# A change to a kernel

A Trainium2 kernel in Tile. Each change is traced through the code before it is run; then its result is given, and at the end why.

## The inputs

From the reference program:

~~~python
D_MODEL = 1024
BATCH = 1
SEQ = 512
DEPTH = 2
N_A = DEPTH // 2
N_B = DEPTH - N_A
D_FF = 2816
LRU_WIDTH = D_MODEL
LRU_BLOCKS = 4
LRU_BW = LRU_WIDTH // LRU_BLOCKS
CONV_W = 4
LRU_C = 8.0
N_HEADS = 16
HEAD_DIM = 64
D_ATTN = N_HEADS * HEAD_DIM
Q_BLOCK = 128
EPS = 1e-6
kernel_name = "yoco_rglru_stickbreaking_macaron"
_drawn_inputs = setup_inputs
def setup_inputs(seed: int = 0) -> dict:
    key = jax.random.key(seed)
    keys = jax.random.split(key, 32)
    counter = [0]
    f32 = jnp.float32
    def nk():
        k = keys[counter[0]]
        counter[0] += 1
        return k
    def w(shape, fan_in, scale=1.0):
        return jax.random.normal(nk(), shape, f32) * (scale * fan_in ** -0.5)
    def gain(shape):
        return 1.0 + 0.02 * jax.random.normal(nk(), shape, f32)
    def bias(shape):
        return 0.02 * jax.random.normal(nk(), shape, f32)
    a0 = jax.random.uniform(nk(), (N_A, LRU_WIDTH), f32, 0.9, 0.999)
    return {
        "x": jax.random.normal(nk(), (BATCH, SEQ, D_MODEL), f32),
        "ffn1_norm": gain((DEPTH, D_MODEL)),
        "ffn1_w13": w((DEPTH, D_MODEL, 2 * D_FF), D_MODEL),
        "ffn1_w2": w((DEPTH, D_FF, D_MODEL), D_FF, 0.5),
        "mix_norm": gain((DEPTH, D_MODEL)),
        "a_w_in": w((N_A, D_MODEL, 2 * LRU_WIDTH), D_MODEL),
        "a_conv_w": w((N_A, CONV_W, LRU_WIDTH), CONV_W),
        "a_conv_b": bias((N_A, LRU_WIDTH)),
        "a_w_r": w((N_A, LRU_BLOCKS, LRU_BW, LRU_BW), LRU_BW),
        "a_b_r": bias((N_A, LRU_WIDTH)),
        "a_w_i": w((N_A, LRU_BLOCKS, LRU_BW, LRU_BW), LRU_BW),
        "a_b_i": bias((N_A, LRU_WIDTH)),
        "a_lambda": jnp.log(a0) - jnp.log1p(-a0),
        "a_w_out": w((N_A, LRU_WIDTH, D_MODEL), LRU_WIDTH),
        "kv_norm": gain((D_MODEL,)),
        "w_kv": w((D_MODEL, 2 * D_ATTN), D_MODEL),
        "k_norm": gain((HEAD_DIM,)),
        "b_w_q": w((N_B, D_MODEL, D_ATTN), D_MODEL),
        "q_norm": gain((N_B, HEAD_DIM)),
        "b_w_o": w((N_B, D_ATTN, D_MODEL), D_ATTN),
        "ffn2_norm": gain((DEPTH, D_MODEL)),
        "ffn2_w13": w((DEPTH, D_MODEL, 2 * D_FF), D_MODEL),
        "ffn2_w2": w((DEPTH, D_FF, D_MODEL), D_FF, 0.5),
    }
def setup_inputs(seed=0):
    import zlib
    import numpy as np
    out = dict(_drawn_inputs(seed))
    spreads = {}
    factors = {'ffn1_norm': 8.0,
     'mix_norm': 4.568,
     'a_b_r': 8.0,
     'a_b_i': 8.0,
     'kv_norm': 14.266,
     'k_norm': 8.0,
     'q_norm': 23.911,
     'ffn2_norm': 8.0,
     'a_conv_b': 2.9}
    for name, (base, spread) in spreads.items():
        noise = np.random.default_rng([zlib.crc32(name.encode()), seed]).standard_normal(out[name].shape)
        drawn = base * np.exp(spread * noise) if base else spread * noise
        out[name] = __import__('jax').numpy.asarray(drawn.astype(out[name].dtype))
    for name, factor in factors.items():
        out[name] = (out[name] * factor).astype(out[name].dtype)
    return out
~~~

## The kernel

This version passes the check below.

~~~python
from contextlib import ExitStack
import concourse.bass as bass
import concourse.tile as tile
from concourse import mybir
from concourse._compat import with_exitstack
F32 = mybir.dt.float32
F32R = mybir.dt.float32r
AF = mybir.ActivationFunctionType
ALU = mybir.AluOpType
P = 128
S = 512
D = 1024
KT = D // P
DFF = 2816
FT = DFF // P
THIRDS = ((0, 8), (8, 16), (16, 22))
NH = 16
HD = 64
NPAIR = NH // 2
NCH = S // P
NBLK = 4
EPS = 1e-6
LRU_C = 8.0
G_FFN1, G_MIX, G_FFN2, G_KV = (0, 32), (8, 40), (16, 48), 24
C_CONVW, C_CONVB, C_BR, C_BI, C_LAM, C_KG, C_QG, NPRM = 56, 88, 96, 104, 112, 120, 121, 122
class Weights:
    def __init__(self, nc, pool, plan, ahead):
        self.nc, self.pool, self.plan, self.ahead = nc, pool, plan, ahead
        self.ready, self.at = [], 0
    def _emit(self, j):
        key, src, cols, hi_eng, lo_eng = self.plan[j]
        nc = self.nc
        raw = self.pool.tile([P, 1024], F32, tag="w_raw", name=f"wr{j}")
        hi = self.pool.tile([P, 1024], F32R, tag="w_hi", name=f"wh{j}")
        lo = self.pool.tile([P, 1024], F32R, tag="w_lo", name=f"wl{j}")
        nc.sync.dma_start(raw[:, :cols], src)
        if hi_eng == "act":
            nc.scalar.copy(out=hi[:, :cols], in_=raw[:, :cols])
        else:
            nc.gpsimd.tensor_scalar(out=hi[:, :cols], in0=raw[:, :cols], scalar1=1.0, scalar2=0.0, op0=ALU.mult, op1=ALU.add)
        eng = nc.vector if lo_eng == "dve" else nc.gpsimd
        eng.tensor_tensor(out=lo[:, :cols], in0=raw[:, :cols], in1=hi[:, :cols].bitcast(F32), op=ALU.subtract)
        self.ready.append((key, hi, lo))
    def get(self, key):
        while len(self.ready) < min(len(self.plan), self.at + 1 + self.ahead):
            self._emit(len(self.ready))
        k, hi, lo = self.ready[self.at]
        assert k == key, (k, key)
        self.ready[self.at] = None
        self.at += 1
        return hi, lo
@with_exitstack
def trunk(ctx, tc, a, out):
    nc = tc.nc
    PSUM, DRAM = bass.MemoryType.PSUM, bass.MemoryType.DRAM
    cp = ctx.enter_context(tc.tile_pool(name="cp", bufs=1))
    xp = ctx.enter_context(tc.tile_pool(name="xp", bufs=8))
    hp = ctx.enter_context(tc.tile_pool(name="hp", bufs=8))
    wp = ctx.enter_context(tc.tile_pool(name="wp", bufs=3))
    tp = ctx.enter_context(tc.tile_pool(name="tp", bufs=2))
    pp = ctx.enter_context(tc.tile_pool(name="pp", bufs=8, space=PSUM))
    dp = ctx.enter_context(tc.tile_pool(name="dp", bufs=8, space=DRAM))
    def psum(name):
        return pp.tile([P, S], F32, tag="ps", name=name)
    def temp(tag, name, dt=F32, bufs=2, shape=None):
        return tp.tile(shape or [P, S], dt, tag=tag, name=name, bufs=bufs)
    def mm(o, l, r, start, stop):
        nc.tensor.matmul(o, l, r, start=start, stop=stop, skip_group_check=True)
    prm = cp.tile([P, NPRM], F32, name="prm")
    nc.scalar.dma_start(prm, a["prm"])
    epsc = cp.tile([P, 1], F32, name="epsc")
    nc.vector.memset(epsc, EPS)
    onesf = cp.tile([P, P], F32, name="onesf")
    nc.vector.memset(onesf, 1.0)
    cf = cp.tile([P, P], F32, name="cf")
    def sel(name, cmp, sign, val):
        t = cp.tile([P, P], F32R, name=name)
        nc.gpsimd.affine_select(out=cf, in_=onesf, compare_op=cmp, fill=0.0, base=0, pattern=[[-sign, P]], channel_multiplier=sign)
        nc.vector.tensor_scalar(out=t, in0=cf, scalar1=val, scalar2=None, op0=ALU.mult)
        return t
    ntri = sel("ntri", ALU.is_ge, 1, -1.0)
    ident = sel("ident", ALU.is_equal, 1, 1.0)
    nones = cp.tile([P, P], F32R, name="nones")
    nc.vector.tensor_scalar(out=nones, in0=onesf, scalar1=-1.0, scalar2=None, op0=ALU.mult)
    blk = cp.tile([P, P], F32, name="blk")
    nc.vector.memset(blk, 0.0)
    nc.vector.memset(blk[0:HD, 0:HD], 1.0)
    nc.vector.memset(blk[HD:P, HD:P], 1.0)
    mask2 = cp.tile([P, 2, P], F32R, name="mask2")
    mask0 = cp.tile([P, 2, P], F32R, name="mask0")
    nc.vector.memset(cf, 0.0)
    nc.gpsimd.affine_select(out=cf, in_=cf, compare_op=ALU.is_gt, fill=-1e30, base=0, pattern=[[1, P]], channel_multiplier=-1)
    nc.vector.tensor_copy(mask2[:, 0], cf)
    nc.vector.tensor_copy(mask2[:, 1], cf)
    nc.vector.tensor_copy(mask0[:, 0], cf)
    nc.vector.memset(mask0[:, 1].bitcast(F32), 0.0)
    def small(name):
        return cp.tile([P, KT], F32, name=name)
    lam = prm[:, C_LAM:C_LAM + KT]
    c4, cm8, le, ls, lq, lt = (small(n) for n in ("c4", "cm8", "le", "ls", "lq", "lt"))
    nc.scalar.activation(out=le, in_=lam, func=AF.Abs)
    nc.scalar.activation(out=le, in_=le, func=AF.Exp, scale=-1.0)
    nc.vector.tensor_scalar(out=lt, in0=le, scalar1=2.0, scalar2=None, op0=ALU.add)
    nc.vector.reciprocal(out=lt, in_=lt)
    nc.vector.tensor_tensor(out=ls, in0=le, in1=lt, op=ALU.mult)
    nc.vector.tensor_tensor(out=lq, in0=ls, in1=ls, op=ALU.mult)
    nc.vector.tensor_scalar(out=lt, in0=lq, scalar1=1.0 / 15, scalar2=1.0 / 13, op0=ALU.mult, op1=ALU.add)
    for n in (11, 9, 7, 5, 3, 1):
        nc.vector.tensor_tensor(out=lt, in0=lt, in1=lq, op=ALU.mult)
        nc.vector.tensor_scalar(out=lt, in0=lt, scalar1=1.0 / n, scalar2=None, op0=ALU.add)
    nc.vector.tensor_tensor(out=lt, in0=lt, in1=ls, op=ALU.mult)
    nc.vector.tensor_scalar(out=ls, in0=lam, scalar1=-1.0, scalar2=0.0, op0=ALU.mult, op1=ALU.max)
    nc.vector.scalar_tensor_tensor(out=lt, in0=lt, scalar=2.0, in1=ls, op0=ALU.mult, op1=ALU.add)
    nc.vector.tensor_scalar(out=c4, in0=lt, scalar1=LRU_C / 2, scalar2=None, op0=ALU.mult)
    nc.vector.tensor_scalar(out=cm8, in0=lt, scalar1=-LRU_C, scalar2=None, op0=ALU.mult)
    kg, qg = cp.tile([P, 1], F32, name="kg"), cp.tile([P, 1], F32, name="qg")
    nc.vector.tensor_scalar(out=kg, in0=prm[:, C_KG:C_KG + 1], scalar1=-1.0 / (2 * HD), scalar2=None, op0=ALU.mult)
    nc.vector.tensor_scalar(out=qg, in0=prm[:, C_QG:C_QG + 1], scalar1=-1.0 / (2 * HD * HD ** 0.5), scalar2=None, op0=ALU.mult)
    plan = []
    def plan_w(key, src, hi="act", lo="dve", cols=1024):
        plan.append((key, src, cols, hi, lo))
    def plan_ffn(n, l):
        for lo, hi in THIRDS:
            for i in range(lo, hi):
                plan_w((n, l, "g", i), a[f"{n}_w13"][l, i])
                plan_w((n, l, "u", i), a[f"{n}_w13"][l, FT + i])
            for m in range(KT):
                plan_w((n, l, "d", lo, m), a[f"{n}_w2"][l, m, :, lo * P:hi * P], cols=(hi - lo) * P)
    plan_ffn("ffn1", 0)
    for m in range(KT):
        plan_w(("rec", m), a["w_in"][KT + m])
        if m % 2 == 1 and m > 1:
            plan_w(("ri", m // 2 - 1), a["w_ri"][m // 2 - 1])
    plan_w(("gate", 0), a["w_in"][0])
    plan_w(("ri", NBLK - 1), a["w_ri"][NBLK - 1])
    for m in range(1, KT):
        plan_w(("gate", m), a["w_in"][m])
    for m in range(KT):
        plan_w(("wout", m), a["w_out"][m])
    plan_ffn("ffn2", 0)
    for p in range(NPAIR):
        plan_w(("k", p), a["w_k"][p])
    for g in range(2):
        for c in range(4):
            plan_w(("v", g, c), a["w_v"][g, c])
    plan_ffn("ffn1", 1)
    for p in range(NPAIR):
        plan_w(("q", p), a["w_q"][p])
    for m in range(KT):
        plan_w(("wo", m), a["w_o"][m])
    plan_ffn("ffn2", 1)
    W = Weights(nc, wp, plan, 2)
    def gain(idx, kt):
        return prm[:, idx + kt:idx + kt + 1]
    def steps(ps, wt, ht, n=KT):
        hi, lo = wt
        todo = []
        for j in range(n):
            ws = slice(j * P, (j + 1) * P)
            xh, xl = ht[j]
            todo += [(hi[:, ws], xh, j == 0, False), (hi[:, ws], xl, False, False), (lo[:, ws], xh, False, j == n - 1)]
        return [lambda t=t: mm(ps, *t) for t in todo]
    def product(ps, wt, ht, n=KT):
        for f in steps(ps, wt, ht, n):
            f()
    def product2(pa, wa, pb, wb, ht, n=KT):
        fa, fb = steps(pa, wa, ht, n), steps(pb, wb, ht, n)
        c = 3 * (n - 1)
        for f in fa[:c] + fb[:c] + fa[c:] + fb[c:]:
            f()
    class Norm:
        def __init__(self, name):
            self.name, self.acc = name, None
        def add(self, m, xt, dests):
            sq = temp("sq", f"sq_{self.name}{m}")
            nc.scalar.activation(out=sq, in_=xt, func=AF.Square)
            if m == 0:
                self.acc = temp("acc", f"acc_{self.name}", bufs=1)
                nc.vector.tensor_copy(self.acc, sq)
            else:
                nc.vector.tensor_tensor(out=self.acc, in0=self.acc, in1=sq, op=ALU.add)
            for g, tag, lst in dests:
                lst.append(split_gain(xt, gain(g, m), tag, f"{self.name}{tag}{m}"))
        def rstd(self):
            ps = psum(f"ss_{self.name}")
            nc.tensor.matmul(ps, onesf, self.acc, start=True, stop=True)
            y = temp("rs", f"rs_{self.name}", bufs=2)
            t = temp("sq", f"rt_{self.name}")
            nc.scalar.preload_act_table_set("natural_log_exp_and_others")
            nc.scalar.activation(out=y, in_=ps, func=AF.Ln, scale=1.0 / D, bias=epsc)
            nc.scalar.activation(out=y, in_=y, func=AF.Exp, scale=-0.5)
            nc.scalar.activation(out=t, in_=y, func=AF.Square)
            nc.vector.scalar_tensor_tensor(out=t, in0=ps, scalar=D * EPS, in1=t, op0=ALU.add, op1=ALU.mult)
            nc.vector.scalar_tensor_tensor(out=y, in0=t, scalar=-3.0 * D, in1=y, op0=ALU.add, op1=ALU.mult)
            nc.vector.tensor_scalar(out=y, in0=y, scalar1=-0.5 / D, scalar2=None, op0=ALU.mult)
            return y
    def split_gain(xt, g, tag, name):
        hi = hp.tile([P, S], F32R, tag=tag + "h", name=name + "h")
        lo = hp.tile([P, S], F32R, tag=tag + "l", name=name + "l")
        nc.scalar.activation(out=hi, in_=xt, func=AF.Identity, scale=g)
        nc.vector.scalar_tensor_tensor(out=lo, in0=xt, scalar=g, in1=hi.bitcast(F32), op0=ALU.mult, op1=ALU.subtract)
        return hi, lo
    def split(xt, tag, name):
        hi = hp.tile([P, S], F32R, tag=tag + "h", name=name + "h")
        lo = hp.tile([P, S], F32R, tag=tag + "l", name=name + "l")
        nc.scalar.copy(out=hi, in_=xt)
        nc.vector.tensor_tensor(out=lo, in0=xt, in1=hi.bitcast(F32), op=ALU.subtract)
        return hi, lo
    def ffn(n, l, ht, rs, after):
        r = None
        for lo_t, hi_t in THIRDS:
            act = []
            for i in range(lo_t, hi_t):
                pg, pu = psum(f"pg{n}{l}{i}"), psum(f"pu{n}{l}{i}")
                wg = W.get((n, l, "g", i))
                if i == lo_t:
                    product2(pg, wg, pu, W.get((n, l, "u", i)), ht)
                else:
                    product(pg, wg, ht)
                    product(pu, W.get((n, l, "u", i)), ht)
                if r is None:
                    r = rs()
                tg, tu = temp("t0", f"tg{n}{l}{i}"), temp("t1", f"tu{n}{l}{i}")
                nc.vector.tensor_tensor(out=tg, in0=pg, in1=r, op=ALU.mult)
                nc.scalar.activation(out=tg, in_=tg, func=AF.Silu)
                nc.vector.tensor_tensor(out=tu, in0=pu, in1=r, op=ALU.mult)
                nc.vector.tensor_tensor(out=tu, in0=tu, in1=tg, op=ALU.mult)
                act.append(split(tu, "c", f"a{n}{l}{i}"))
            for m in range(KT):
                pd = psum(f"pd{n}{l}{lo_t}{m}")
                product(pd, W.get((n, l, "d", lo_t, m)), act, hi_t - lo_t)
                nc.vector.scalar_tensor_tensor(out=x[m], in0=pd, scalar=0.5, in1=x[m], op0=ALU.mult, op1=ALU.add)
                if hi_t == FT:
                    after(m, x[m])
    x = [xp.tile([P, S], F32, tag="x", name=f"x{m}") for m in range(KT)]
    n0 = Norm("n0")
    h = []
    for m in range(KT):
        (nc.scalar if m % 2 else nc.sync).dma_start(x[m], a["x"][:, m])
    for m in range(KT):
        n0.add(m, x[m], [(G_FFN1[0], "a", h)])
    n1, h1 = Norm("n1"), []
    ffn("ffn1", 0, h, n0.rstd, lambda m, t: n1.add(m, t, [(G_MIX[0], "a", h1)]))
    r1 = None
    xc, xcs, hs = {}, {}, {}
    def recurrent(m):
        nonlocal r1
        ps = psum(f"rec{m}")
        product(ps, W.get(("rec", m)), h1)
        if r1 is None:
            r1 = n1.rstd()
        rec = temp("rec", f"rect{m}", shape=[P, S + 3])
        nc.gpsimd.memset(rec[:, 0:3], 0.0)
        nc.vector.tensor_tensor(out=rec[:, 3:], in0=ps, in1=r1, op=ALU.mult)
        xc[m] = hp.tile([P, S], F32, tag="bh", name=f"xc{m}")
        nc.scalar.activation(out=xc[m], in_=rec[:, 3:], func=AF.Identity, scale=gain(C_CONVW + 3 * KT, m), bias=gain(C_CONVB, m))
        for k in range(3):
            nc.vector.scalar_tensor_tensor(out=xc[m], in0=rec[:, k:k + S], scalar=gain(C_CONVW + k * KT, m), in1=xc[m], op0=ALU.mult, op1=ALU.add)
        xcs[m] = split(xc[m], "c", f"xc{m}")
    def gates(b):
        hi, lo = W.get(("ri", b))
        wv = [t.rearrange("p (g k c) -> p g k c", g=2, k=2) for t in (hi, lo)]
        ri = {}
        for m in (2 * b, 2 * b + 1):
            for g in range(2):
                ps = psum(f"ri{m}{g}")
                ms = slice((m % 2) * P, (m % 2) * P + P)
                for k in range(2):
                    xh, xl = xcs[2 * b + k]
                    mm(ps, wv[0][:, g, k, ms], xh, k == 0, False)
                    mm(ps, wv[0][:, g, k, ms], xl, False, False)
                    mm(ps, wv[1][:, g, k, ms], xh, False, k == 1)
                t = temp("g", f"g{g}_{m}", bufs=8)
                nc.scalar.activation(out=t, in_=ps, func=AF.Sigmoid, bias=gain((C_BR, C_BI)[g], m))
                ri[m, g] = t
        for m in (2 * b, 2 * b + 1):
            r, i = ri[m, 0], ri[m, 1]
            a0 = temp("t2", f"a0_{m}")
            s = temp("t3", f"s_{m}")
            nc.scalar.activation(out=a0, in_=r, func=AF.Exp, scale=cm8[:, m:m + 1])
            nc.scalar.activation(out=r, in_=r, func=AF.Tanh, scale=c4[:, m:m + 1])
            nc.vector.tensor_scalar(out=a0, in0=a0, scalar1=1.0, scalar2=None, op0=ALU.add)
            nc.vector.scalar_tensor_tensor(out=s, in0=r, scalar=1.0, in1=a0, op0=ALU.add, op1=ALU.mult)
            nc.vector.scalar_tensor_tensor(out=s, in0=s, scalar=-4.0, in1=a0, op0=ALU.add, op1=ALU.mult)
            nc.gpsimd.tensor_scalar(out=a0, in0=s, scalar1=-0.5, scalar2=-1.0, op0=ALU.mult, op1=ALU.add)
            nc.gpsimd.tensor_tensor(out=i, in0=i, in1=xc[m], op=ALU.mult)
            ri[m] = (r, i, a0, s)
        for m in (2 * b, 2 * b + 1):
            r, i, a0, s = ri[m]
            nc.scalar.activation(out=r, in_=r, func=AF.Sqrt)
            nc.vector.scalar_tensor_tensor(out=s, in0=r, scalar=-0.5, in1=s, op0=ALU.mult, op1=ALU.mult)
            nc.vector.tensor_tensor(out=i, in0=i, in1=s, op=ALU.mult)
            hs[m] = hp.tile([P, S], F32, tag="bl", name=f"hs{m}")
            nc.vector.tensor_tensor_scan(out=hs[m], data0=a0, data1=i, initial=0.0, op0=ALU.mult, op1=ALU.add)
    for m in range(KT):
        recurrent(m)
        if m % 2 == 1 and m > 1:
            gates(m // 2 - 1)
    ys = []
    gp0 = psum("gate0")
    product(gp0, W.get(("gate", 0)), h1)
    gates(NBLK - 1)
    for m in range(KT):
        if m == 0:
            ps = gp0
        else:
            ps = psum(f"gate{m}")
            product(ps, W.get(("gate", m)), h1)
        t = temp("t0", f"gt{m}")
        nc.vector.tensor_tensor(out=t, in0=ps, in1=r1, op=ALU.mult)
        nc.scalar.activation(out=t, in_=t, func=AF.Gelu_apprx_tanh)
        nc.vector.tensor_tensor(out=t, in0=t, in1=hs[m], op=ALU.mult)
        ys.append(split(t, "c", f"y{m}"))
    n2, h2 = Norm("n2"), []
    for m in range(KT):
        ps = psum(f"wout{m}")
        product(ps, W.get(("wout", m)), ys)
        nc.vector.tensor_tensor(out=x[m], in0=ps, in1=x[m], op=ALU.add)
        n2.add(m, x[m], [(G_FFN2[0], "a", h2)])
    n3, h3, hkv = Norm("n3"), [], []
    ffn("ffn2", 0, h2, n2.rstd, lambda m, t: n3.add(m, t, [(G_KV, "b", hkv), (G_FFN1[1], "a", h3)]))
    r3 = None
    def head_norm(ps, r, g, name, dst):
        kx, t = temp("t0", "kx" + name), temp("t2", "t" + name)
        nc.vector.tensor_tensor(out=kx, in0=ps, in1=r, op=ALU.mult)
        nc.scalar.activation(out=t, in_=kx, func=AF.Square)
        yield
        ss = psum("hs" + name)
        y = temp("t1", "y" + name)
        nc.tensor.matmul(ss, blk, t, start=True, stop=True)
        nc.scalar.activation(out=y, in_=ss, func=AF.Ln, scale=1.0 / HD, bias=epsc)
        nc.scalar.activation(out=y, in_=y, func=AF.Exp, scale=-0.5)
        nc.scalar.activation(out=t, in_=y, func=AF.Square)
        nc.vector.scalar_tensor_tensor(out=t, in0=ss, scalar=HD * EPS, in1=t, op0=ALU.add, op1=ALU.mult)
        nc.vector.scalar_tensor_tensor(out=y, in0=t, scalar=-3.0 * HD, in1=y, op0=ALU.add, op1=ALU.mult)
        nc.vector.scalar_tensor_tensor(out=y, in0=kx, scalar=g, in1=y, op0=ALU.mult, op1=ALU.mult)
        hi, lo = temp("t3", "kh" + name, F32R), temp("t4", "kl" + name, F32R)
        nc.gpsimd.tensor_scalar(out=hi, in0=y, scalar1=1.0, scalar2=0.0, op0=ALU.mult, op1=ALU.add)
        nc.vector.tensor_tensor(out=lo, in0=y, in1=hi.bitcast(F32), op=ALU.subtract)
        for j, t in enumerate((hi, lo)):
            for e in range(2):
                nc.sync.dma_start(dst[e, j], t[e * HD:(e + 1) * HD].bitcast(F32))
    def run(g):
        if g is not None:
            next(g, None)
    kd, vd = [], []
    pend = None
    for p in range(NPAIR):
        ps = psum(f"k{p}")
        product(ps, W.get(("k", p)), hkv)
        if r3 is None:
            r3 = n3.rstd()
            sc = psum("ssc")
            for s in range(NCH):
                nc.tensor.matmul(sc[:, 2 * s:2 * s + 2], n3.acc[:, s * P:(s + 1) * P], onesf[:, 0:2], start=True, stop=True)
            rc, rt = cp.tile([P, 2 * NCH], F32, name="rc"), cp.tile([P, 2 * NCH], F32, name="rct")
            scv = sc[:, 0:2 * NCH]
            nc.scalar.activation(out=rc, in_=scv, func=AF.Ln, scale=1.0 / D, bias=epsc)
            nc.scalar.activation(out=rc, in_=rc, func=AF.Exp, scale=-0.5)
            nc.scalar.activation(out=rt, in_=rc, func=AF.Square)
            nc.vector.scalar_tensor_tensor(out=rt, in0=scv, scalar=D * EPS, in1=rt, op0=ALU.add, op1=ALU.mult)
            nc.vector.scalar_tensor_tensor(out=rc, in0=rt, scalar=-3.0 * D, in1=rc, op0=ALU.add, op1=ALU.mult)
            nc.vector.tensor_scalar(out=rc, in0=rc, scalar1=-0.5 / D, scalar2=None, op0=ALU.mult)
        run(pend)
        kd.append(dp.tile([2, 2, HD, S], F32, tag="kd", name=f"kd{p}"))
        pend = head_norm(ps, r3, kg, f"k{p}", kd[p])
        run(pend)
    for g in range(2):
        pv = [psum(f"v{g}{s}") for s in range(NCH)]
        for c in range(4):
            hi, lo = W.get(("v", g, c))
            for s in range(NCH):
                ss = slice(s * P, (s + 1) * P)
                for k in range(2):
                    xh, xl = hkv[2 * c + k]
                    ks = slice(k * S, (k + 1) * S)
                    mm(pv[s], xh[:, ss], hi[:, ks], c == 0 and k == 0, False)
                    mm(pv[s], xh[:, ss], lo[:, ks], False, False)
                    mm(pv[s], xl[:, ss], hi[:, ks], False, c == 3 and k == 1)
            if c == 1:
                run(pend)
                pend = None
        vt = [dp.tile([2, P, NCH, P], F32, tag="vd", name=f"vd{g}{j}") for j in range(4)]
        for s in range(NCH):
            hi, lo = temp("t3", f"vh{g}{s}", F32R), temp("t4", f"vl{g}{s}", F32R)
            nc.scalar.activation(out=hi, in_=pv[s], func=AF.Identity, scale=rc[:, 2 * s:2 * s + 1])
            nc.vector.scalar_tensor_tensor(out=lo, in0=pv[s], scalar=rc[:, 2 * s:2 * s + 1], in1=hi.bitcast(F32), op0=ALU.mult, op1=ALU.subtract)
            for j in range(4):
                for e, t in enumerate((hi, lo)):
                    nc.sync.dma_start(vt[j][e, :, s, :], t[:, j * P:(j + 1) * P].bitcast(F32))
        vd += vt
    n4, h4 = Norm("n4"), []
    ffn("ffn1", 1, h3, lambda: r3, lambda m, t: n4.add(m, t, [(G_MIX[1], "a", h4)]))
    r4 = None
    qd = [dp.tile([2, 2, HD, S], F32, tag="qd", name=f"qd{p}") for p in range(NPAIR)]
    os_ = []
    UNITS = ((3, (0, 1)), (2, (0, 1)), (1, (0,)), (1, (1,)), (0, (0,)), (0, (1,)))
    NU = len(UNITS)
    def load_pair(p):
        qq = {}
        kk = []
        for e in range(2):
            for j in range(2):
                t = hp.tile([P, S], F32R, tag="ch", name=f"qp{p}{e}{j}")
                for d in range(2):
                    nc.sync.dma_start(t[d * HD:(d + 1) * HD].bitcast(F32), qd[p][e, j])
                qq[e, j] = t
            t = hp.tile([P, S], F32R, tag="cl", name=f"kp{p}{e}")
            nc.sync.dma_start(t.bitcast(F32), kd[p][e].rearrange("a d t -> (a d) t"))
            kk.append(t)
        vv = []
        for e in range(2):
            t = hp.tile([P, NCH, P], F32R, tag="cl", name=f"vp{p}{e}")
            nc.sync.dma_start(t.bitcast(F32), vd[p][e])
            vv.append(t)
        return qq, kk, vv
    class Unit:
        def __init__(self, pair, u):
            self.pair, (self.i, self.es) = pair, UNITS[u]
            self.t0 = self.i * P
            self.ne = len(self.es)
            self.wide = max(S - self.t0, 2 * P)
            self.pad = self.wide - (S - self.t0)
            self.nm = f"{pair.p}_{u}"
        def view(self, t):
            return t[:, 0:self.ne * self.wide].rearrange("p (e t) -> p e t", e=self.ne)
        def two(self, src, hi, lo):
            pad = self.pad
            if pad:
                nc.gpsimd.memset(hi[:, :, 0:pad].bitcast(F32), 0.0)
                nc.gpsimd.memset(lo[:, :, 0:pad].bitcast(F32), 0.0)
            nc.gpsimd.tensor_scalar(out=hi[:, :, pad:], in0=src, scalar1=1.0, scalar2=0.0, op0=ALU.mult, op1=ALU.add)
            nc.vector.tensor_tensor(out=lo[:, :, pad:], in0=src, in1=hi[:, :, pad:].bitcast(F32), op=ALU.subtract)
        def scores(self):
            pr, pad, nm = self.pair, self.pad, self.nm
            self.z = zv = self.view(psum("z" + nm))
            ks, ts = slice(self.t0, self.t0 + P), slice(S - self.wide, S)
            for j, e in enumerate(self.es):
                mm(zv[:, j], pr.k[e][:, ks], pr.q[e, 0][:, ts], j == 0, False)
                mm(zv[:, j], pr.k[e][:, ks], pr.q[e, 1][:, ts], False, False)
            if self.ne == 2:
                mm(zv[:, :, pad:pad + P], ident, mask2, False, False)
            else:
                mm(zv[:, 0, 0:2 * P], ident, mask0.rearrange("p a b -> p (a b)"), False, False)
            zz = zv[:, :, pad:]
            ee = self.view(temp("t0", "E" + nm))[:, :, pad:]
            ss = self.view(temp("t1", "sp" + nm))[:, :, pad:]
            self.sph = self.view(hp.tile([P, S], F32R, tag="bl", name="sph" + nm))
            self.spl = self.view(temp("g", "spl" + nm, F32R, bufs=8))
            nc.scalar.activation(out=ee, in_=zz, func=AF.Abs)
            nc.scalar.activation(out=ee, in_=ee, func=AF.Exp, scale=-1.0)
            nc.scalar.activation(out=ee, in_=ee, func=AF.Ln, bias=1.0)
            nc.vector.scalar_tensor_tensor(out=ss, in0=zz, scalar=0.0, in1=ee, op0=ALU.max, op1=ALU.add)
            self.two(ss, self.sph, self.spl)
        def weights(self):
            pr, pad, zv = self.pair, self.pad, self.z
            for j, e in enumerate(self.es):
                for wd, th, tl in pr.later[e]:
                    mm(zv[:, j, self.wide - wd:], nones, th, False, False)
                    mm(zv[:, j, self.wide - wd:], nones, tl, False, False)
                mm(zv[:, j], ntri, self.sph[:, j], False, False)
                mm(zv[:, j], ntri, self.spl[:, j], False, True)
                pr.later[e].append((self.wide, self.sph[:, j], self.spl[:, j]))
            ww = self.view(temp("t2", "w" + self.nm))[:, :, pad:]
            self.wh, self.wl = (self.view(temp(t, t + self.nm, F32R)) for t in ("t3", "t4"))
            nc.scalar.activation(out=ww, in_=zv[:, :, pad:], func=AF.Exp)
            self.two(ww, self.wh, self.wl)
        def values(self):
            pr, i = self.pair, self.i
            if i == NCH - 1:
                pr.O = [psum(f"O{pr.p}{e}") for e in range(2)]
            for j, e in enumerate(self.es):
                ov = pr.O[e][:, S - self.wide:]
                mm(ov, pr.v[0][:, i], self.wh[:, j], i == NCH - 1, False)
                mm(ov, pr.v[0][:, i], self.wl[:, j], False, False)
                mm(ov, pr.v[1][:, i], self.wh[:, j], False, i == 0)
                if i == 0:
                    if e == 0:
                        pr.o = hp.tile([P, S], F32, tag="bh", name=f"o{pr.p}")
                        os_.append(pr.o)
                    rows = slice(e * HD, (e + 1) * HD)
                    nc.scalar.copy(out=pr.o[rows], in_=pr.O[e][rows])
    class Pair:
        def __init__(self, p):
            self.p, self.later = p, ([], [])
            self.q, self.k, self.v = load_pair(p)
    def query(p):
        ps = psum(f"q{p}")
        return steps(ps, W.get(("q", p)), h4), lambda: head_norm(ps, r4, qg, f"q{p}", qd[p])
    pend = None
    EARLY = 4
    for p in range(EARLY):
        fs, after = query(p)
        for f in fs:
            f()
        if r4 is None:
            r4 = n4.rstd()
        run(pend)
        pend = after()
        run(pend)
    at = {}
    def do_at(g, f):
        at.setdefault(g, []).append(f)
    do_at(1, lambda gen=pend: run(gen))
    def start_query(p, g0, n):
        st = {}
        def begin():
            st["fs"], st["after"] = query(p)
        def part(j):
            if j == 0:
                begin()
            fs = st["fs"]
            for f in fs[j * len(fs) // n:(j + 1) * len(fs) // n]:
                f()
            if j == n - 1:
                st["gen"] = st["after"]()
                run(st["gen"])
        for j in range(n):
            do_at(g0 + j, lambda j=j: part(j))
        do_at(g0 + n + 1, lambda: run(st["gen"]))
    QN = 9
    for p in range(EARLY, NPAIR):
        start_query(p, 1 + (p - EARLY) * QN, QN)
    G = NPAIR * NU
    pairs, units = {}, []
    def unit(g):
        p = g // NU
        if p not in pairs:
            pairs[p] = Pair(p)
        return Unit(pairs[p], g % NU)
    LEAD = 2
    for g in range(-LEAD, G + 1):
        if g + LEAD < G:
            units.append(unit(g + LEAD))
            units[-1].scores()
        for f in at.get(g, ()):
            f()
        if 0 <= g < G:
            units[g].weights()
        if g >= 1:
            units[g - 1].values()
    os_ = [split(t, "a", f"o{p}") for p, t in enumerate(os_)]
    n5, h5 = Norm("n5"), []
    for m in range(KT):
        ps = psum(f"wo{m}")
        product(ps, W.get(("wo", m)), os_)
        nc.vector.tensor_tensor(out=x[m], in0=ps, in1=x[m], op=ALU.add)
        n5.add(m, x[m], [(G_FFN2[1], "a", h5)])
    ffn("ffn2", 1, h5, n5.rstd, lambda m, t: nc.sync.dma_start(out[:, m], t))
def _lay_out(i):
    import numpy as np
    def mtiles(w):
        k, m = w.shape
        return w.reshape(k // P, P, m // P, P).transpose(2, 1, 0, 3).reshape(m // P, P, k)
    def cols(v):
        return v.reshape(-1, P).T
    g = {}
    g["x"] = i["x"][0].T.reshape(KT, P, S).transpose(1, 0, 2)
    for n in ("ffn1", "ffn2"):
        g[f"{n}_w13"] = np.stack([mtiles(w) for w in i[f"{n}_w13"]])
        g[f"{n}_w2"] = np.stack([mtiles(w) for w in i[f"{n}_w2"]])
    g["w_in"], g["w_out"] = mtiles(i["a_w_in"][0]), mtiles(i["a_w_out"][0])
    ri = np.stack([i["a_w_r"][0], i["a_w_i"][0]])
    g["w_ri"] = ri.reshape(2, NBLK, 2, P, 256).transpose(1, 3, 0, 2, 4).reshape(NBLK, P, 1024)
    g["w_k"] = mtiles(i["w_kv"][:, :D])
    g["w_v"] = i["w_kv"][:, D:].reshape(4, 2, P, 2, S).transpose(3, 0, 2, 1, 4).reshape(2, 4, P, 1024)
    g["w_q"], g["w_o"] = mtiles(i["b_w_q"][0]), mtiles(i["b_w_o"][0])
    vec = []
    for l in range(2):
        vec += [cols(i["ffn1_norm"][l]), cols(i["mix_norm"][l]), cols(i["ffn2_norm"][l])]
        if l == 0:
            vec.append(cols(i["kv_norm"]))
    vec += [cols(w) for w in i["a_conv_w"][0]]
    vec += [cols(i[n][0]) for n in ("a_conv_b", "a_b_r", "a_b_i", "a_lambda")]
    vec += [np.concatenate([v, v])[:, None] for v in (i["k_norm"], i["q_norm"][0])]
    g["prm"] = np.concatenate(vec, axis=1)
    return {k: np.ascontiguousarray(v) for k, v in g.items()}
def kernel(**inputs):
    import numpy as _np
    import concourse.bacc as _bacc
    import concourse.tile as _tile
    from concourse import mybir as _mybir
    from concourse.bass_utils import run_bass_kernel_spmd as _run
    nc = _bacc.Bacc("TRN2", target_bir_lowering=False, num_devices=1)
    arrays, args = {}, {}
    for name, v in _lay_out({k: _np.asarray(v) for k, v in inputs.items()}).items():
        arrays[f"in_{name}"] = v
        args[name] = nc.dram_tensor(f"in_{name}", v.shape, _mybir.dt.from_np(v.dtype), kind="ExternalInput").ap()
    out = nc.dram_tensor("out_0", (P, KT, S), F32, kind="ExternalOutput").ap()
    with _tile.TileContext(nc) as tc:
        trunk(tc, args, out)
    r = _run(nc, [arrays], core_ids=[0])
    got = r.results[0]["out_0"]
    return _np.ascontiguousarray(got.transpose(2, 1, 0).reshape(1, S, D))
~~~

## The check

Each version is built for the chip and then run in the instruction-level simulator with its race detector on. The run must end, and the outputs must be finite and agree with the reference within bounds. A version can fail by a data race, a semaphore race, a deadlock, NaN or inf, wrong values, a read of memory that it has not written, or a refusal by the build. The simulator fills memory that was never written with NaN and refuses most reads of bytes that still belong to an earlier tile. Tile gives a tile its slot at its first write; tiles of one tag take their slots in the order in which the code first writes them, while other ready work may be reordered; a deadlock over slots is found when the kernel is built.

## Change 1, to the kernel above

~~~diff
--- before.py
+++ after.py
@@ -588,7 +588,9 @@
         args[name] = nc.dram_tensor(f"in_{name}", v.shape, _mybir.dt.from_np(v.dtype), kind="ExternalInput").ap()
     out = nc.dram_tensor("out_0", (P, KT, S), F32, kind="ExternalOutput").ap()
     with _tile.TileContext(nc) as tc:
-        trunk(tc, args, out)
+        engines = {_mybir.EngineType.PE, _mybir.EngineType.Activation, _mybir.EngineType.DVE, _mybir.EngineType.Pool}
+        with tc.manual_schedule(engines=engines):
+            trunk(tc, args, out)
     r = _run(nc, [arrays], core_ids=[0])
     got = r.results[0]["out_0"]
     return _np.ascontiguousarray(got.transpose(2, 1, 0).reshape(1, S, D))
~~~

### Trace

1. Single hunk, in `kernel`: `trunk(tc, args, out)` is now traced inside `tc.manual_schedule(engines=engines)` with PE, Activation, DVE and Pool. No buffer, bank, tag, shape or index changes. What is altered is the issue order on those four engines, from scheduler-chosen to the order of the code. SP is outside the set. The body of `manual_schedule` is not printed; its name and arguments are taken as per-engine code order.

2. Code order must now satisfy every slot wait. A first write that waits for a slot holds everything behind it on its own engine. The Trainium skill states that ScalarE and VectorE queues are strict FIFO. So each tag needs a check: does a tile's first write precede, in code, the last read of the tile whose slot it needs, and does that read depend on later work of the same engine?

3. Weights, bufs=3, ahead=2. `get` of entry n emits up to n+2; entry n+2 takes the slot of n-1, already read in code. In `product2`, `W.get(u)` is called before the matmuls of g: it emits n+3, which needs the slot of n. ACT's copy n+3 waits for PE's products of n and n+1's interleaving; those need only entries n, n+1 and `ht`, all produced earlier. That wait crosses engines without a cycle.

4. Attention, tag `bl`, 8 slots. `sph` of unit 0 is read until `weights` of unit 5. At g=5, `scores` of unit 7 is issued first, so units 0..7 are live: exactly 8. At g=6 units 0..5 are free. Tag `g` has the same count, 8 of 8. `ch` and `cl` take 4 tiles per pair, so at most 8 for two pairs. These fit.

5. PSUM, 8 banks: z of g, g+1, g+2 is 3, `O` 2, query 1, head norm 1, total 7. `t3`/`t4` hold `wh` of g-1 and g, 2 of 2; a head norm tile between them is released by its DMAs before `weights(g)` needs the slot. `t0` and `t2` hold a suspended `kx`/`t` and one transient. `acc` (bufs=1) is read by each `rstd` before the next norm begins. No cycle in any of these.

6. Tag `a` through the layers. h1 is written in `after` of the last third, after the last gate/up products read h. h2 comes after the gate products with `ys` in tag `c`. h3 and h4 follow the same pattern as h1. Each predecessor is dead in code order.

7. The end differs. `os_ = [split(t, "a", f"o{p}") ...]` fills all 8 slots of `ah` and all 8 of `al`. Then the loop over m runs `product(ps, W.get(("wo", m)), os_)` and `n5.add(m, x[m], [(G_FFN2[1], "a", h5)])`. Every product m=0..7 reads all eight `os_` pairs, so no `ah` slot is released before product 7.

8. Trip m=0: `get(("wo",0))` has emitted weights wo0, wo1, wo2 with ACT copies. Product 0 runs, DVE adds into x[0], ACT squares. `split_gain` then issues ACT `activation(out=hi, ..., func=AF.Identity, scale=g)`, the first write of h5[0] hi in `ah`. It needs a ninth slot and waits for product 7.

9. Can PE reach product 7? Trip m=1 calls `get(("wo",1))`, which emits wo3 with `nc.scalar.copy(out=hi...)`, since `plan_w(("wo", m), ...)` uses hi="act". In ACT code order this copy sits behind the blocked Identity. PE does products 1 and 2 with wo1 and wo2, then product 3 needs wo3 hi. Cycle: Identity(h5[0]) waits for product 7, product 7 waits for product 3, product 3 waits for the copy of wo3, which waits behind Identity(h5[0]). Under free scheduling the copies could pass the waiting Identity; h5 tiles keep their order among themselves either way, and the weight tag is another tag.

10. Does DVE or SP break it? DVE's lo for wo3 itself reads hi of wo3. SP can only load raw. Neither frees an `ah` slot.

11. Weighing: the `product2` wait and the 8-of-8 counts close. The cycle at the output projection involves fixed counts, independent of timing, and would be found while slots are assigned at build. No value or race fault can precede it. Forecast: deadlock over the `ah` slots between `os_` and h5.

Verdict before the run: it deadlocks (chance of passing: 4 in 100).

### Result

The version deadlocked.

~~~text
DeadlockException: Deadlock detected!
Tile n5a0h_11661 (needed by I-11663, InstActivation from kernel.py::200) is waiting for a slot of tag 'ah' of pool 'hp' (bufs=8); all of that tag's slots are held by o0h_11593, o1h_11597, o2h_11601, o3h_11605, o4h_11609, o5h_11613, o6h_11617, o7h_11621.
Tile wr262_11783 (needed by I-11786, InstDMACopy from kernel.py::36) is waiting for a slot of tag 'w_raw' of pool 'wp' (bufs=3); all of that tag's slots are held by wr259_11666, wr260_11705, wr261_11744.
If the tiles on a line above must be live at the same time, raise bufs= for their tag or give some of them another tag.
  line 590, in kernel: with _tile.TileContext(nc) as tc:
~~~

## Trying a fix

Steps 7 to 9 found this: n5a0h is h5[0] hi, refused an ah slot by o0h to o7h, and wr259 to wr261 are wo3 to wo5, still raw behind it. h5 needs tiles already dead here; tag b holds only attention leftovers.

~~~diff
--- before.py
+++ after.py
@@ -546,5 +546,5 @@
         product(ps, W.get(("wo", m)), os_)
         nc.vector.tensor_tensor(out=x[m], in0=ps, in1=x[m], op=ALU.add)
-        n5.add(m, x[m], [(G_FFN2[1], "a", h5)])
+        n5.add(m, x[m], [(G_FFN2[1], "b", h5)])
     ffn("ffn2", 1, h5, n5.rstd, lambda m, t: nc.sync.dma_start(out[:, m], t))
 def _lay_out(i):
~~~

The o tiles in bh have their last reads in the splits before this loop, and the sph tiles in bl have theirs by the last weights call, so eight h5 pairs fit without waiting for product 7. No tag, count or byte is added, and the last ffn puts its activations in c. The remaining risk is a second code-order cycle hidden earlier or later; recounting the norms, weights, PSUM and attention tags finds none. Chance of passing: 90 in 100.

The patched version passed the check.

The patched version builds and passes the simulator, though it was not run on a chip. That confirms the cure for this check, and that no second deadlock lay behind the first. All four engines stay in code order, and neither a buffer nor an ordering is added. Putting the `os_` splits in tag `c`, as `ys` does for `wout`, would also free `a` by the printed code, but no run tested it.

## Why change 1 failed

The rule that decides the case is that, in code order, a first write waiting for a slot holds back all later work of its engine, so that work must not be needed to free the slot. It comes from the code and the message. Before the change the weight copies could pass the waiting `Identity`, while the `ah` and weight tags kept their own orders. Tag `b` removes the wait itself.

On a chip. The build stops while the instructions are being ordered, so no program exists and nothing reaches a chip.

The trace in hindsight. The forecast was right, and steps 7 to 9 decided it. Recounted: at `get(("wo", 1))`, `self.at` is 257, so the ready list is filled up to 257 + 1 + 2 = 260 entries. The last one emitted is index 259, which is wo3, and product 3 is the first that lacks its weights.

Step 1 took `manual_schedule` to mean code order per engine without its body being printed; the message fits this reading. Step 4 counts too many live tiles for `bl` and `g`, and step 11 repeats its 8 of 8. Units 2 and 4 serve only e = 0, and their `sph` and `spl` have their last reads in `weights` of unit 4. So at g=5 units 0, 1, 3, 5, 6 and 7 are live, which is six. The peak is seven, units 0 to 6, when `scores` of unit 6 is issued at g=4. The conclusion that these tags fit stands. The lines of steps 4 and 5 are kept by the patched version, which builds and passes with them.

To carry over. When a change pins engines to code order, find each tile whose first write waits for a slot released only by later work, and check whether that work is, or needs directly or through other engines, an instruction placed behind the write on the same engine, such as a prefetched weight copy.
